# A change to a kernel

A Trainium2 kernel in Tile. Each change is traced through the code before it is run; then its result is given, and at the end why.

## The inputs

From the reference program:

~~~python
D_MODEL = 2048
BATCH = 1
SEQ = 512
DEPTH = 1
CHUNK = 64
EPS = 1e-6
HG_HEADS = 8
HG_KDIM = 128
HG_VDIM = 128
HG_KW = HG_HEADS * HG_KDIM
HG_VW = HG_HEADS * HG_VDIM
AT_HEADS = 8
AT_HDIM = 128
AT_W = AT_HEADS * AT_HDIM
BAND_CHUNKS = 9
REL_CLIP = 128
MIX_WIDTH = HG_VW + AT_W
IN_SPLITS = (HG_KW, HG_KW, HG_VW, HG_VW, AT_W, AT_W, AT_W)
IN_COLS = sum(IN_SPLITS)
D_FF = 5632
CONV_W = 3
kernel_name = "hybrid_hgrn2_chunkattn_convffn"
_drawn_inputs = setup_inputs
def setup_inputs(seed: int = 0) -> dict:
    key = jax.random.key(seed)
    ks = jax.random.split(key, 16)
    f32 = jnp.float32
    nrm = lambda k, shape, s: jax.random.normal(k, shape, f32) * s
    return {
        "x": nrm(ks[0], (BATCH, SEQ, D_MODEL), 1.0),
        "g_mix": 1.0 + nrm(ks[1], (DEPTH, D_MODEL), 0.02),
        "w_in": nrm(ks[2], (DEPTH, D_MODEL, IN_COLS), D_MODEL ** -0.5),
        "hg_lb": nrm(ks[3], (DEPTH + 1, HG_KW), 1.0),
        "hg_out_gain": 1.0 + nrm(ks[4], (DEPTH, HG_VW), 0.02),
        "q_gain": 1.0 + nrm(ks[5], (DEPTH, AT_HDIM), 0.02),
        "k_gain": 1.0 + nrm(ks[6], (DEPTH, AT_HDIM), 0.02),
        "rel_bias": nrm(ks[7], (DEPTH, AT_HEADS, 2 * REL_CLIP + 1), 0.1),
        "at_out_gain": 1.0 + nrm(ks[8], (DEPTH, AT_W), 0.02),
        "w_out": nrm(ks[9], (DEPTH, MIX_WIDTH, D_MODEL), MIX_WIDTH ** -0.5),
        "g_ffn": 1.0 + nrm(ks[10], (DEPTH, D_MODEL), 0.02),
        "w_up": nrm(ks[11], (DEPTH, D_MODEL, 2 * D_FF), D_MODEL ** -0.5),
        "conv_w": nrm(ks[12], (DEPTH, CONV_W, 2 * D_FF), CONV_W ** -0.5),
        "conv_b": nrm(ks[13], (DEPTH, 2 * D_FF), 0.02),
        "w_down": nrm(ks[14], (DEPTH, D_FF, D_MODEL), D_FF ** -0.5),
    }
def setup_inputs(seed=0):
    import zlib
    import numpy as np
    out = dict(_drawn_inputs(seed))
    spreads = {}
    factors = {'hg_out_gain': 84.957,
     'q_gain': 4.198,
     'k_gain': 4.667,
     'at_out_gain': 52.764,
     'g_ffn': 13.192,
     'conv_b': 12.95,
     'rel_bias': 3.009}
    for name, (base, spread) in spreads.items():
        noise = np.random.default_rng([zlib.crc32(name.encode()), seed]).standard_normal(out[name].shape)
        drawn = base * np.exp(spread * noise) if base else spread * noise
        out[name] = __import__('jax').numpy.asarray(drawn.astype(out[name].dtype))
    for name, factor in factors.items():
        out[name] = (out[name] * factor).astype(out[name].dtype)
    return out
~~~

## The kernel

This version passes the check below. Parts that the changes do not touch are left out, as marked.

~~~python
from contextlib import ExitStack
import concourse.bass as bass
import concourse.tile as tile
from concourse import mybir
from concourse.masks import make_identity
from concourse._compat import with_exitstack
F32 = mybir.dt.float32
F32R = mybir.dt.float32r
U8 = mybir.dt.uint8
AF = mybir.ActivationFunctionType
ALU = mybir.AluOpType
PSUM = bass.MemoryType.PSUM
P = 128
T = 512
KT = 16
NH = 8
NT = 4
EPS = 1e-6
NPAIR_FF = 44
N_WARM = 12
NGRP = 11
LEVELS = (64, 32, 16)
MASKED = ((16, 0, 16), (4, 0, 4), (8, 0, 4), (8, 4, 8), (2, 0, 2))
NM = 64 * len(MASKED)
EW = 639
NEG = -3.0e38
C_GMIX = 0
C_GFFN = C_GMIX + 16
C_LB0 = C_GFFN + 16
C_LB1 = C_LB0 + 8
C_HGAIN = C_LB1 + 8
C_ATGAIN = C_HGAIN + 8
C_QG = C_ATGAIN + 8
C_KG = C_QG + 1
C_CB = C_KG + 1
C_CW = C_CB + 88
NC = C_CW + 3 * 88
@with_exitstack
def block_kernel(ctx: ExitStack, tc: tile.TileContext, xT, wst, cols, bias_t, masks, yT):
    nc = tc.nc
    nc.scalar.preload_act_table_set("natural_log_exp_and_others")
    cst = ctx.enter_context(tc.tile_pool(name="cst", bufs=1))
    wp = ctx.enter_context(tc.tile_pool(name="wp", bufs=3))
    actp = ctx.enter_context(tc.tile_pool(name="actp", bufs=48))
    vop = ctx.enter_context(tc.tile_pool(name="vop", bufs=18))
    wkp = ctx.enter_context(tc.tile_pool(name="wkp", bufs=11))
    mvp = ctx.enter_context(tc.tile_pool(name="mvp", bufs=1))
    smp = ctx.enter_context(tc.tile_pool(name="smp", bufs=8))
    ps_mm = ctx.enter_context(tc.tile_pool(name="ps_mm", bufs=4, space=PSUM))
    ps_mx = ctx.enter_context(tc.tile_pool(name="ps_mx", bufs=4, space=PSUM))
    cnt = [0]
    def nm(s):
        cnt[0] += 1
        return f"{s}{cnt[0]}"
    def act_t():
        return actp.tile([P, T], F32R, tag="act", name=nm("act"))
    def vo_t():
        return vop.tile([P, T], F32, tag="vo", name=nm("vo"))
    def wk_t():
        return wkp.tile([P, T], F32, tag="wk", name=nm("wk"))
    def sm_t():
        return smp.tile([P, 8], F32, tag="sm", name=nm("sm"))
    def mm_t():
        return ps_mm.tile([P, T], F32, tag="mm", name=nm("mm"))
    def mx_t():
        return ps_mx.tile([P, T], F32, tag="mx", name=nm("mx"))
    V = nc.vector
    A = nc.scalar
    G = nc.gpsimd
    PE = nc.tensor
    def c3(ap, n):
        return ap.rearrange("p (a b) -> p a b", a=n)
    n_w = wst.shape[0]
    wstate = {"prep": 0, "use": 0}
    wq = []
    LOOK = 2
    def prep_w(n=1):
        i = wstate["prep"]
        if i >= n_w:
            return
        wstate["prep"] += 1
        raw = wp.tile([P, 1024], F32, tag="raw", name=nm("raw"))
        w = 1024 // n
        for j in range(n):
            nc.sync.dma_start(out=raw[:, j * w:(j + 1) * w], in_=wst[i][:, j * w:(j + 1) * w])
        hi = wp.tile([P, 1024], F32R, tag="whi", name=nm("whi"))
        lo = wp.tile([P, 1024], F32R, tag="wlo", name=nm("wlo"))
        for j in range(n):
            c = slice(j * w, (j + 1) * w)
            A.copy(out=hi[:, c], in_=raw[:, c])
        for j in range(n):
            c = slice(j * w, (j + 1) * w)
            V.tensor_tensor(out=lo[:, c], in0=raw[:, c], in1=hi[:, c].bitcast(F32), op=ALU.subtract)
        wq.append((hi, lo))
    def next_w():
        while len(wq) < 1 + LOOK and wstate["prep"] < n_w:
            prep_w()
        return wq.pop(0)
    def mm3(ps, sh, sl, mh, ml, start, stop):
        PE.matmul(ps, lhsT=sh, rhs=mh, start=start, stop=False)
        PE.matmul(ps, lhsT=sh, rhs=ml, start=False, stop=False)
        PE.matmul(ps, lhsT=sl, rhs=mh, start=False, stop=stop)
    colt = cst.tile([P, NC], F32, name="colt")
    gmx = cst.tile([P, KT], F32, name="gmx")
    xr = [vo_t() for _ in range(KT)]
    xh, xl = [], []
    def split_scaled(src, gcol, between=None):
        h = act_t()
        l = act_t()
        A.activation(h, src, AF.Copy, scale=gcol)
        if between:
            between()
        V.scalar_tensor_tensor(out=l, in0=src, scalar=gcol, in1=h.bitcast(F32), op0=ALU.mult, op1=ALU.subtract)
        return h, l
    def x_part(kt, between=None):
        h, l = split_scaled(xr[kt], gmx[:, kt:kt + 1], between)
        xh.append(h)
        xl.append(l)
    warm = cst.tile([P, P], F32, name="warm")
    V.memset(warm, 0.0)
    psw = mm_t()
    for i in range(N_WARM):
        PE.matmul(psw[:, 0:P], lhsT=warm, rhs=warm, start=True, stop=True)
    nc.sync.dma_start(out=gmx, in_=cols[:, C_GMIX:C_GMIX + KT])
    nc.sync.dma_start(out=xr[0], in_=xT[0])
    x_part(0, lambda: prep_w(2))
    nc.sync.dma_start(out=xr[1], in_=xT[1])
    x_part(1)
    for j in range(1, 3):
        nc.sync.dma_start(out=xr[2 * j], in_=xT[2 * j])
        prep_w()
        nc.sync.dma_start(out=xr[2 * j + 1], in_=xT[2 * j + 1])
    def col(i):
        return colt[:, i:i + 1]
    mask_t = cst.tile([P, NM], U8, name="mask_t")
    mask_eo = cst.tile([P, P], F32, name="mask_eo")
    kcol = cst.tile([P, 1], F32, name="kcol")
    def load_constants():
        nc.sync.dma_start(out=colt, in_=cols)
        mask_f = wk_t()
        nc.sync.dma_start(out=mask_f[:, :NM], in_=masks[:, :NM])
        V.tensor_copy(out=mask_t, in_=mask_f[:, :NM])
        nc.sync.dma_start(out=mask_eo, in_=masks[:, NM:])
        V.scalar_tensor_tensor(out=kcol, in0=col(C_QG), scalar=float(P) ** -0.5, in1=col(C_KG), op0=ALU.mult, op1=ALU.mult)
    ident = cst.tile([P, P], F32, name="ident")
    make_identity(nc, ident)
    one = cst.tile([P, 1], F32, name="one")
    V.memset(one, 1.0)
    epst = cst.tile([P, 1], F32, name="epst")
    V.memset(epst, EPS)
    on2048 = cst.tile([P, P], F32, name="on2048")
    G.memset(on2048, 1.0 / 2048)
    on1024 = cst.tile([P, P], F32, name="on1024")
    G.memset(on1024, 1.0 / 1024)
    on128 = cst.tile([P, P], F32, name="on128")
    G.memset(on128, 1.0 / 128)
    on1r = cst.tile([P, P], F32R, name="on1r")
    V.tensor_copy(out=on1r, in_=one.broadcast_to([P, P]))
    on128r = cst.tile([P, P], F32R, name="on128r")
    V.tensor_copy(out=on128r, in_=on128)
    rmask = cst.tile([P, T], F32, name="rmask")
    G.memset(rmask, 1.0)
    G.memset(c3(rmask, NT)[:, :, 0:1], 0.0)
    def rstd(r, ms):
        A.activation(r, ms, AF.Ln, bias=epst)
        A.activation(r, r, AF.Exp, scale=-0.5)
        t = wk_t()[:, :r.shape[1]]
        V.scalar_tensor_tensor(out=t, in0=ms, scalar=EPS, in1=r, op0=ALU.add, op1=ALU.mult)
        V.scalar_tensor_tensor(out=t, in0=t, scalar=-0.5, in1=r, op0=ALU.mult, op1=ALU.mult)
        V.scalar_tensor_tensor(out=r, in0=t, scalar=1.5, in1=r, op0=ALU.add, op1=ALU.mult)
    def wkr_t():
        return wkp.tile([P, T], F32R, tag="wk", name=nm("wkr"))
    def split_wk(src):
        h = wkr_t()
        l = wkr_t()
        A.copy(out=h, in_=src)
        V.tensor_tensor(out=l, in0=src, in1=h.bitcast(F32), op=ALU.subtract)
        return h, l
    def head_mean(ps, parts):
        PE.matmul(ps, lhsT=on128r, rhs=parts[0], start=True, stop=False)
        PE.matmul(ps, lhsT=on128r, rhs=parts[1], start=False, stop=True)
    lba = cst.tile([P, 8], F32, name="lba")
    lbb = cst.tile([P, 8], F32, name="lbb")
    lbd = cst.tile([P, 8], F32, name="lbd")
    def lower_bounds():
        l0 = colt[:, C_LB0:C_LB0 + 8]
        l1 = colt[:, C_LB1:C_LB1 + 8]
        m = sm_t()
        e0 = sm_t()
        e1 = sm_t()
        V.tensor_tensor(out=m, in0=l0, in1=l1, op=ALU.max)
        V.tensor_tensor(out=lba, in0=l0, in1=m, op=ALU.subtract)
        V.tensor_tensor(out=lbb, in0=l1, in1=m, op=ALU.subtract)
        A.activation(e0, lba, AF.Exp)
        A.activation(e1, lbb, AF.Exp)
        V.tensor_tensor(out=e0, in0=e0, in1=e1, op=ALU.add)
        A.activation(e0, e0, AF.Ln)
        V.tensor_tensor(out=lba, in0=lba, in1=e0, op=ALU.subtract)
        V.tensor_tensor(out=lbb, in0=lbb, in1=e0, op=ALU.subtract)
        V.tensor_tensor(out=lbd, in0=lbb, in1=lba, op=ALU.subtract)
    ssq = vo_t()
    R1 = cst.tile([P, T], F32, name="R1")
    r1c = cst.tile([P, NT], F32, name="r1c")
    def split(src):
        h = act_t()
        l = act_t()
        A.copy(out=h, in_=src)
        V.tensor_tensor(out=l, in0=src, in1=h.bitcast(F32), op=ALU.subtract)
        return h, l
    def sq_add(acc, src, first):
        if first:
            A.activation(acc, src, AF.Square)
        else:
            t = wk_t()
            A.activation(t, src, AF.Square)
            G.tensor_tensor(out=acc, in0=acc, in1=t, op=ALU.add)
    def finish_r1():
        ps = mm_t()
        PE.matmul(ps, lhsT=on2048, rhs=ssq, start=True, stop=True)
        ps2 = mm_t()
        for i in range(NT):
            PE.matmul(ps2[:, i:i + 1], lhsT=ssq[:, i * P:(i + 1) * P], rhs=on2048[:, 0:1], start=True, stop=True)
        rstd(r1c, ps2[:, 0:NT])
        rstd(R1, ps)
    gens = []
    def tick():
        for g in list(gens):
            try:
                next(g)
            except StopIteration:
                gens.remove(g)
    def drain():
        while gens:
            tick()
    def v_gemm(first=False):
        ps = [mx_t() if first else mm_t() for _ in range(NT)]
        for j in range(8):
            if first:
                if j >= 3:
                    nc.sync.dma_start(out=xr[2 * j], in_=xT[2 * j])
                    nc.sync.dma_start(out=xr[2 * j + 1], in_=xT[2 * j + 1])
                if j:
                    x_part(2 * j)
                    x_part(2 * j + 1)
            wh, wl = next_w()
            if j < 7:
                for k2 in range(2):
                    kt = 2 * j + k2
                    cs = slice(k2 * T, (k2 + 1) * T)
                    for i in range(NT):
                        ts_ = slice(i * P, (i + 1) * P)
                        mm3(ps[i], xh[kt][:, ts_], xl[kt][:, ts_], wh[:, cs], wl[:, cs], kt == 0, False)
                    if first:
                        sq_add(ssq, xr[kt], kt == 0)
                    tick()
            else:
                if first:
                    load_constants()
                    sq_add(ssq, xr[14], False)
                    sq_add(ssq, xr[15], False)
                for i in range(NT):
# ... lines 262 to 269 left out
    def v_evict(ps):
        out = []
        for i in range(NT):
            v = vo_t()
            if i % 2 == 0:
                V.tensor_scalar(out=v, in0=ps[i], scalar1=r1c[:, i:i + 1], scalar2=None, op0=ALU.mult)
            else:
                A.activation(v, ps[i], AF.Copy, scale=r1c[:, i:i + 1])
            out.append(v)
        return out
    def proj():
        ps = mm_t()
        for j in range(2):
            wh, wl = next_w()
            for k in range(8):
                kt = 8 * j + k
                cs = slice(k * P, (k + 1) * P)
                mm3(ps, wh[:, cs], wl[:, cs], xh[kt], xl[kt], kt == 0, kt == KT - 1)
                if k % 4 == 3:
                    tick()
        return ps
    def evict_r1(ps, alloc):
        x = alloc()
        V.tensor_tensor(out=x, in0=ps, in1=R1, op=ALU.mult)
        return x
    def log_sigmoid(x):
        t = wk_t()
        A.activation(t, x, AF.Abs)
        A.activation(t, t, AF.Exp, scale=-1.0)
        A.activation(t, t, AF.Ln, bias=one)
        V.scalar_tensor_tensor(out=t, in0=x, scalar=0.0, in1=t, op0=ALU.min, op1=ALU.subtract)
        return t
    def silu_in_place(x):
        s = log_sigmoid(x)
        A.activation(s, s, AF.Exp)
        G.tensor_tensor(out=x, in0=x, in1=s, op=ALU.mult)
    mixh, mixl = [None] * 16, [None] * 16
    def hg_mixer(h, vt, psf, psq, psg):
        hs = slice((h % 4) * P, (h % 4 + 1) * P)
# ... lines 309 to 312 left out
        ls = log_sigmoid(xf)
        V.tensor_tensor(out=xf, in0=ls, in1=xf, op=ALU.subtract)
        A.activation(xf, xf, AF.Exp, bias=bcol)
        k = xf
        yield
        V.tensor_scalar(out=ls, in0=ls, scalar1=dcol, scalar2=None, op0=ALU.add)
        t = wk_t()
        A.activation(t, ls, AF.Abs)
        A.activation(t, t, AF.Exp, scale=-1.0)
        A.activation(t, t, AF.Ln, bias=one)
        V.tensor_scalar(out=ls, in0=ls, scalar1=0.0, scalar2=acol, op0=ALU.max, op1=ALU.add)
        V.tensor_tensor(out=ls, in0=ls, in1=t, op=ALU.add)
# ... lines 325 to 328 left out
        yield
        def two(ap):
            return ap.rearrange("p (n two) -> p n two", two=2)
        k1 = wk_t()
# ... lines 333 to 336 left out
        A.copy(out=two(k1)[:, :, 1], in_=two(k)[:, :, 1])
# ... lines 338 to 340 left out
        V.tensor_tensor(out=u3, in0=b5[:, :, :, 2:4], in1=b5[:, :, :, 1:2].broadcast_to([P, NT, 32, 2]), op=ALU.subtract)
        A.activation(m3[:, :, 0:64], m3[:, :, 0:64], AF.Exp)
        V.tensor_tensor(out=u3, in0=u3, in1=q5[:, :, :, 2:4], op=ALU.mult)
        V.tensor_copy(out=m3[:, :, 64:P], in_=c3(q, NT)[:, :, 1:P:2])
# ... lines 345 to 347 left out
        A.copy(out=evp[:, 0:256], in_=ev)
        V.tensor_tensor(out=evp[:, 256:], in0=ev, in1=evp[:, 0:256].bitcast(F32), op=ALU.subtract)
# ... lines 350 to 353 left out
        V.tensor_tensor(out=kd3[:, 0:3], in0=b3[:, 0:3], in1=b3[:, 0:3, P - 1:P].broadcast_to([P, 3, P]), op=ALU.subtract)
# ... lines 355 to 359 left out
        def level_prep(hl):
            nb = T // (2 * hl)
            d = wk_t()
            d3, bb = d.rearrange("p (n h) -> p n h", n=nb), b.rearrange("p (n h) -> p n h", n=nb)
            V.tensor_tensor(out=d3, in0=bb, in1=bb[:, :, hl - 1:hl].broadcast_to([P, nb, 2 * hl]), op=ALU.subtract)
            d4, k4, q4 = [a.rearrange("p (n two h) -> p n two h", two=2, h=hl) for a in (d, k, q)]
            A.activation(d4[:, :, 0, :], d4[:, :, 0, :], AF.Exp, scale=-1.0)
            A.activation(d4[:, :, 1, :], d4[:, :, 1, :], AF.Exp)
            G.tensor_tensor(out=d4[:, :, 0, :], in0=d4[:, :, 0, :], in1=k4[:, :, 0, :], op=ALU.mult)
            V.tensor_tensor(out=d4[:, :, 1, :], in0=d4[:, :, 1, :], in1=q4[:, :, 1, :], op=ALU.mult)
            return d
# ... lines 371 to 373 left out
        at = wk_t()
        at3 = c3(at, NT)
        def place(mi, ps, p0, n):
            hl = MASKED[mi][0]
            mk = mask_t[:, mi * 64:(mi + 1) * 64].rearrange("p (n h) -> p n h", h=hl)
            for p in range(n):
                V.copy_predicated(at3[:, p0 + p].rearrange("p (n two h) -> p n two h", two=2, h=hl)[:, :, 1, :],
                                  mk, ps[:, p].rearrange("p (n h) -> p n h", h=hl))
# ... lines 382 to 384 left out
        V.tensor_tensor(out=at3[:, :, 0:P:2], in0=c3(pse[:, 0:256], NT),
                        in1=mask_eo[:, 0:64].unsqueeze(1).broadcast_to([P, NT, 64]), op=ALU.mult)
# ... lines 387 to 389 left out
        V.tensor_tensor(out=at3[:, :, 1:P:2], in0=psd[:, :, 64:P],
                        in1=mask_eo[:, 64:P].unsqueeze(1).broadcast_to([P, NT, 64]), op=ALU.mult)
# ... lines 392 to 396 left out
        V.tensor_copy(out=kn[:, 0:3 * P], in_=pskt[:, 0:3 * P])
        yield
        psl = None
        S = wk_t()
        for li, hl in enumerate(LEVELS):
            if li + 1 < len(LEVELS):
                dn = level_prep(LEVELS[li + 1])
            else:
# ... lines 405 to 410 left out
                m48 = mvp.tile([P, NT, 192], F32, tag="mv", name=nm("mv"))
# ... lines 412 to 456 left out
        for half in range(2):
# ... lines 458 to 475 left out
        psm = mx_t()
# ... lines 477 to 479 left out
        V.scalar_tensor_tensor(out=r, in0=pso, scalar=col(C_HGAIN + h), in1=r, op0=ALU.mult, op1=ALU.mult)
# ... lines 481 to 483 left out
    ssa = cst.tile([P, T], F32, name="ssa")
    def at_bias(h):
        bt = wk_t()
        nc.gpsimd.dma_start(out=bt, in_=bias_t[h])
        G.memset(bt[0:64, 448:512], NEG)
        return bt
    def at_mixer(h, vt, psq, psk, bt):
        hs = slice((h % 4) * P, (h % 4 + 1) * P)
        qh = evict_r1(psq, wk_t)
        kh = evict_r1(psk, wk_t)
        parts = []
# ... lines 495 to 517 left out
        def vor_t():
            return vop.tile([P, T], F32R, tag="vo", name=nm("vor"))
# ... lines 520 to 524 left out
        def scores(i):
# ... lines 526 to 530 left out
            else:
                mm3(pss[:, :n], qhi[:, c], qlo[:, c], khi[:, :n], klo[:, :n], True, True)
            s = wk_t()
            sm = sm_t()
            V.tensor_tensor(out=s[:, :n], in0=pss[:, :n], in1=bt[:, T - n:], op=ALU.add)
            V.tensor_reduce(out=sm[:, 0:1], in_=s[:, :n], axis=mybir.AxisListType.X, op=ALU.max, negate=True)
            A.activation(s[:, :n], s[:, :n], AF.Exp, bias=sm[:, 0:1], accum_out=sm[:, 1:2])
            V.reciprocal(out=sm[:, 2:3], in_=sm[:, 1:2])
            V.tensor_scalar(out=s[:, :n], in0=s[:, :n], scalar1=sm[:, 2:3], scalar2=None, op0=ALU.mult)
            return s
        def transposes(i, s):
            psp = mx_t()
            for j in range(i + 1):
                PE.transpose(out=psp[:, j * P:(j + 1) * P], in_=s[:, j * P:(j + 1) * P], identity=ident)
            for j in range(i + 1):
                src = psp[:, j * P:(j + 1) * P]
                if j == 3:
                    V.tensor_copy(out=pt3[:, 0:P], in_=src)
                else:
                    c = slice((i - j) * P, (i - j + 1) * P)
                    A.copy(out=pth[j][:, c], in_=src)
                    V.tensor_tensor(out=ptl[j][:, c], in0=src, in1=pth[j][:, c].bitcast(F32), op=ALU.subtract)
        ss = []
        for i in range(NT + 2):
            if i < NT:
                ss.append(scores(i))
            if i >= 2:
                transposes(i - 2, ss[i - 2])
            yield
        pso = mx_t()
        for j in range(3):
            c, n = slice(j * P, (j + 1) * P), T - j * P
            mm3(pso[:, j * P:], vhi[:, c], vlo[:, c], pth[j][:, :n], ptl[j][:, :n], j == 0, False)
        PE.matmul(pso[:, 3 * P:], lhsT=vt[3][:, hs], rhs=pt3[:, 0:P], start=False, stop=True)
        o = vo_t()
        A.activation(o, pso, AF.Copy, scale=col(C_ATGAIN + h))
        sq_add(ssa, pso, h == 0)
        oat[h] = o
    for blk in range(2):
        psv = v_gemm(first=(blk == 0))
        if blk:
            vt = v_evict(psv)
        for h in range(4 * blk, 4 * blk + 4):
# ... lines 574 to 578 left out
            pq = proj()
            pg = proj()
            g = hg_mixer(h, vt, pf, pq, pg)
            next(g)
            gens.append(g)
    for blk in range(2):
        vt = v_evict(v_gemm())
        for h in range(4 * blk, 4 * blk + 4):
# ... lines 587 to 590 left out
            next(g)
            gens.append(g)
    acc = [None] * KT
    def load_acc(c):
        if c < KT:
            acc[c] = vo_t()
            nc.gpsimd.dma_start(out=acc[c], in_=xT[c])
    def out_half(half, after):
        for c in range(KT):
            if half == 0:
                load_acc(c)
            wh, wl = next_w()
            ps = mm_t()
            for k in range(8):
                cs = slice(k * P, (k + 1) * P)
                m = half * 8 + k
                mm3(ps, wh[:, cs], wl[:, cs], mixh[m], mixl[m], k == 0, k == 7)
                if k == 3:
                    tick()
            tick()
            after(c, ps)
    def after_hg(c, ps):
        V.tensor_tensor(out=acc[c], in0=ps, in1=acc[c], op=ALU.add)
        if not gens:
            idle[0] += 1
            if idle[0] > 1:
                at_finish()
    idle = [0]
    def at_finish():
        if mixh[8] is None:
            psm = mx_t()
            PE.matmul(psm, lhsT=on1024, rhs=ssa, start=True, stop=True)
            r = wk_t()
            rstd(r, psm)
            for h in range(NH):
                V.tensor_tensor(out=oat[h], in0=oat[h], in1=r, op=ALU.mult)
                mixh[8 + h], mixl[8 + h] = split(oat[h])
    out_half(0, after_hg)
    drain()
    at_finish()
    hh, hl_ = [None] * KT, [None] * KT
    ss2 = ssa
    def after_at(c, ps):
        V.tensor_tensor(out=acc[c], in0=ps, in1=acc[c], op=ALU.add)
        hh[c], hl_[c] = split_scaled(acc[c], col(C_GFFN + c))
        sq_add(ss2, acc[c], c == 0)
    out_half(1, after_at)
    R2 = R1
    def finish_r2():
        psm = mx_t()
        PE.matmul(psm, lhsT=on2048, rhs=ss2, start=True, stop=True)
        rstd(R2, psm)
    def conv(ps, ct):
        u = wk_t()
        y = wk_t()
        V.tensor_tensor(out=u, in0=ps, in1=R2, op=ALU.mult)
        w = C_CW + 3 * ct
        A.activation(y, u, AF.Identity, bias=col(C_CB + ct), scale=col(w + 2))
        V.scalar_tensor_tensor(out=y[:, 1:], in0=u[:, :T - 1], scalar=col(w + 1), in1=y[:, 1:], op0=ALU.mult, op1=ALU.add)
        V.scalar_tensor_tensor(out=y[:, 2:], in0=u[:, :T - 2], scalar=col(w), in1=y[:, 2:], op0=ALU.mult, op1=ALU.add)
        return y
    def up_tile(first):
        ps = mm_t()
        for j in range(2):
            wh, wl = next_w()
            for k in range(8):
                kt = 8 * j + k
                cs = slice(k * P, (k + 1) * P)
                mm3(ps, wh[:, cs], wl[:, cs], hh[kt], hl_[kt], kt == 0, kt == KT - 1)
        if first:
            finish_r2()
        return ps
    def up_group(g):
        out = []
        for j in range(4 * g, 4 * g + 4):
            pa = up_tile(j == 0)
            ya = conv(pa, j)
            pg = up_tile(False)
            yg = conv(pg, NPAIR_FF + j)
            A.activation(yg, yg, AF.Silu)
            V.tensor_tensor(out=ya, in0=ya, in1=yg, op=ALU.mult)
            out.append(split(ya))
        return out
    def down_group(g, m):
        for c2 in range(8):
            wh, wl = next_w()
            for cc in range(2):
                c = 2 * c2 + cc
                parts = [slice(0, T)] if g < NGRP - 1 or c < KT - 1 else [slice(0, 256), slice(256, T)]
                pss = []
                for t in parts:
                    ps = mx_t()
                    pss.append(ps)
                    for k in range(4):
                        cs = slice((cc * 4 + k) * P, (cc * 4 + k + 1) * P)
                        mm3(ps[:, t], wh[:, cs], wl[:, cs], m[k][0][:, t], m[k][1][:, t], k == 0, k == 3)
                if g < NGRP - 1:
                    V.tensor_tensor(out=acc[c], in0=ps, in1=acc[c], op=ALU.add)
                    continue
                eng = nc.gpsimd if c < KT - 3 else nc.sync
                for t, ps in zip(parts, pss):
                    V.tensor_tensor(out=acc[c][:, t], in0=ps[:, t], in1=acc[c][:, t], op=ALU.add)
                    eng.dma_start(out=yT[c][:, t], in_=acc[c][:, t])
    prev = up_group(0)
    for g in range(1, NGRP):
        cur = up_group(g)
        down_group(g - 1, prev)
        prev = cur
    down_group(NGRP - 1, prev)
def _level_masks(np):
    m = np.zeros((P, len(MASKED) + 2, 64), np.float32)
    for li, (h, s0, s1) in enumerate(MASKED):
        up = [t for t in range(P) if (t // h) % 2 == 1]
        for i, t in enumerate(up):
            b = t // (2 * h)
            m[b * 2 * h + s0:b * 2 * h + s1, li, i] = 1
    for i in range(64):
        m[2 * i, -2, i] = 1
        m[2 * i:2 * i + 2, -1, i] = 1
    return m.reshape(P, NM + P)
def _tiles_ct(np, w):
    K, C = w.shape
    return w.reshape(2, 8, P, C // P, P).transpose(3, 0, 2, 1, 4).reshape(C // P, 2, P, 1024)
def _weight_stream(np, w_in, w_out, w_up, w_down):
    ct = _tiles_ct(np, w_in)
    hq, hf, hi, hg, aq, ak, av = [8 * i for i in range(7)]
    st = np.empty((408, P, 1024), np.float32)
    n = 0
    def put(a):
        nonlocal n
        a = a.reshape(-1, P, 1024)
        st[n:n + a.shape[0]] = a
        n += a.shape[0]
    def vblk(c0):
        w = w_in[:, c0:c0 + 512].reshape(8, 2, P, 512).transpose(0, 2, 1, 3)
        put(w)
    for blk in range(2):
        vblk(2048 + 512 * blk)
        for h in range(4 * blk, 4 * blk + 4):
            for s in (hf, hq, hg):
                put(ct[s + h])
    for blk in range(2):
        vblk(6144 + 512 * blk)
        for h in range(4 * blk, 4 * blk + 4):
            for s in (aq, ak):
                put(ct[s + h])
    for half in range(2):
        w = w_out[1024 * half:1024 * (half + 1)]
        put(w.reshape(8, P, 16, P).transpose(2, 1, 0, 3))
    cu = _tiles_ct(np, w_up)
    def up(g):
        for j in range(4 * g, 4 * g + 4):
            put(cu[j])
            put(cu[NPAIR_FF + j])
    def down(g):
        w = w_down[512 * g:512 * (g + 1)]
        put(w.reshape(4, P, 8, 2, P).transpose(2, 1, 3, 0, 4))
    up(0)
    for g in range(1, NGRP):
        up(g)
        down(g - 1)
    down(NGRP - 1)
    assert n == 408
    return st
def _colsT(np, a, n):
    return a.reshape(n, P).T
def kernel(x, g_mix, w_in, hg_lb, hg_out_gain, q_gain, k_gain, rel_bias, at_out_gain, w_out, g_ffn,
           w_up, conv_w, conv_b, w_down):
    import numpy as np
    import concourse.bacc as bacc
    from concourse.bass_utils import run_bass_kernel_spmd
    f = lambda a: np.asarray(a)
    x, g_mix, w_in, hg_lb, hg_out_gain, q_gain, k_gain, rel_bias, at_out_gain, w_out, g_ffn, w_up, conv_w, conv_b, w_down = map(
        f, (x, g_mix, w_in, hg_lb, hg_out_gain, q_gain, k_gain, rel_bias, at_out_gain, w_out, g_ffn, w_up, conv_w, conv_b, w_down))
    cols = np.empty((P, NC), np.float32)
    cols[:, C_GMIX:C_GMIX + 16] = _colsT(np, g_mix[0], 16)
    cols[:, C_GFFN:C_GFFN + 16] = _colsT(np, g_ffn[0], 16)
    cols[:, C_LB0:C_LB0 + 8] = _colsT(np, hg_lb[0], 8)
    cols[:, C_LB1:C_LB1 + 8] = _colsT(np, hg_lb[1], 8)
    cols[:, C_HGAIN:C_HGAIN + 8] = _colsT(np, hg_out_gain[0], 8)
    cols[:, C_ATGAIN:C_ATGAIN + 8] = _colsT(np, at_out_gain[0], 8)
    cols[:, C_QG] = q_gain[0]
    cols[:, C_KG] = k_gain[0]
    cols[:, C_CB:C_CB + 88] = _colsT(np, conv_b[0], 88)
    cols[:, C_CW:C_CW + 264] = conv_w[0].reshape(3, 88, P).transpose(2, 1, 0).reshape(P, 264)
    bias_e = np.empty((NH, EW), np.float32)
    bias_e[:, :384] = rel_bias[0][:, 256:257]
    bias_e[:, 384:] = rel_bias[0][:, 255:0:-1]
    bias_t = np.empty((NH, P, T), np.float32)
    for t in range(P):
        bias_t[:, t] = bias_e[:, P - 1 - t:P - 1 - t + T]
    arrays = {
        "xT": np.ascontiguousarray(x[0].T).reshape(KT, P, T),
        "wst": _weight_stream(np, w_in[0], w_out[0], w_up[0], w_down[0]),
        "cols": cols,
        "bias_t": bias_t,
        "masks": _level_masks(np),
    }
    nc = bacc.Bacc("TRN2", target_bir_lowering=False, num_devices=1)
    aps = {n: nc.dram_tensor(n, a.shape, mybir.dt.from_np(a.dtype), kind="ExternalInput").ap() for n, a in arrays.items()}
    yT = nc.dram_tensor("yT", (KT, P, T), F32, kind="ExternalOutput").ap()
    with tile.TileContext(nc) as tc:
        block_kernel(tc, aps["xT"], aps["wst"], aps["cols"], aps["bias_t"], aps["masks"], yT)
    r = run_bass_kernel_spmd(nc, [arrays], core_ids=[0])
    y = np.asarray(r.results[0]["yT"]).reshape(2048, T)
    return y.T.reshape(1, T, 2048)
~~~

## The check

Each version is built for the chip and then run in the instruction-level simulator with its race detector on. The run must end, and the outputs must be finite and agree with the reference within bounds. A version can fail by a data race, a semaphore race, a deadlock, NaN or inf, wrong values, a read of memory that it has not written, or a refusal by the build. The simulator fills memory that was never written with NaN and refuses most reads of bytes that still belong to an earlier tile. Tile gives a tile its slot at its first write; tiles of one tag take their slots in the order in which the code first writes them, while other ready work may be reordered; a deadlock over slots is found when the kernel is built.

## Change 1, to the kernel above

~~~diff
--- before.py
+++ after.py
@@ -6,6 +6,8 @@
 from concourse._compat import with_exitstack
 F32 = mybir.dt.float32
 F32R = mybir.dt.float32r
+F16 = mybir.dt.float16
+BF16 = mybir.dt.bfloat16
 U8 = mybir.dt.uint8
 AF = mybir.ActivationFunctionType
 ALU = mybir.AluOpType
@@ -19,7 +21,13 @@
 NPAIR_FF = 44
 N_WARM = 12
 NGRP = 11
+N_LEAD = 4
+H = 256
+BND = 16000.0
 LEVELS = (64, 32, 16)
+N_MIX = 144
+N_DOWN = N_MIX + 16 + 4 * (NPAIR_FF - N_LEAD)
+N_W = N_DOWN + 8 * NGRP
 MASKED = ((16, 0, 16), (4, 0, 4), (8, 0, 4), (8, 4, 8), (2, 0, 2))
 NM = 64 * len(MASKED)
 EW = 639
@@ -43,11 +51,13 @@
     wp = ctx.enter_context(tc.tile_pool(name="wp", bufs=3))
     actp = ctx.enter_context(tc.tile_pool(name="actp", bufs=48))
     vop = ctx.enter_context(tc.tile_pool(name="vop", bufs=18))
-    wkp = ctx.enter_context(tc.tile_pool(name="wkp", bufs=11))
-    mvp = ctx.enter_context(tc.tile_pool(name="mvp", bufs=1))
     smp = ctx.enter_context(tc.tile_pool(name="smp", bufs=8))
     ps_mm = ctx.enter_context(tc.tile_pool(name="ps_mm", bufs=4, space=PSUM))
     ps_mx = ctx.enter_context(tc.tile_pool(name="ps_mx", bufs=4, space=PSUM))
+    mixers = ctx.enter_context(ExitStack())
+    wkp = mixers.enter_context(tc.tile_pool(name="wkp", bufs=11))
+    mvp = mixers.enter_context(tc.tile_pool(name="mvp", bufs=1))
+    pools = {"wk": wkp}
     cnt = [0]
     def nm(s):
         cnt[0] += 1
@@ -57,7 +67,7 @@
     def vo_t():
         return vop.tile([P, T], F32, tag="vo", name=nm("vo"))
     def wk_t():
-        return wkp.tile([P, T], F32, tag="wk", name=nm("wk"))
+        return wkp.tile([P, T], F32, tag="wk", name=nm("wk")) if pools["wk"] else vo_t()
     def sm_t():
         return smp.tile([P, 8], F32, tag="sm", name=nm("sm"))
     def mm_t():
@@ -70,13 +80,12 @@
     PE = nc.tensor
     def c3(ap, n):
         return ap.rearrange("p (a b) -> p a b", a=n)
-    n_w = wst.shape[0]
-    wstate = {"prep": 0, "use": 0}
+    wstate = {"prep": 0, "end": N_MIX + 16}
     wq = []
     LOOK = 2
     def prep_w(n=1):
         i = wstate["prep"]
-        if i >= n_w:
+        if i >= wstate["end"]:
             return
         wstate["prep"] += 1
         raw = wp.tile([P, 1024], F32, tag="raw", name=nm("raw"))
@@ -93,7 +102,7 @@
             V.tensor_tensor(out=lo[:, c], in0=raw[:, c], in1=hi[:, c].bitcast(F32), op=ALU.subtract)
         wq.append((hi, lo))
     def next_w():
-        while len(wq) < 1 + LOOK and wstate["prep"] < n_w:
+        while len(wq) < 1 + LOOK and wstate["prep"] < wstate["end"]:
             prep_w()
         return wq.pop(0)
     def mm3(ps, sh, sl, mh, ml, start, stop):
@@ -156,6 +165,8 @@
     G.memset(on128, 1.0 / 128)
     on1r = cst.tile([P, P], F32R, name="on1r")
     V.tensor_copy(out=on1r, in_=one.broadcast_to([P, P]))
+    on1b = cst.tile([P, P], BF16, name="on1b")
+    V.tensor_copy(out=on1b, in_=one.broadcast_to([P, P]))
     on128r = cst.tile([P, P], F32R, name="on128r")
     V.tensor_copy(out=on128r, in_=on128)
     rmask = cst.tile([P, T], F32, name="rmask")
@@ -628,6 +639,12 @@
     out_half(0, after_hg)
     drain()
     at_finish()
+    mixers.close()
+    zp = ctx.enter_context(tc.tile_pool(name="zp", bufs=1))
+    urp = ctx.enter_context(tc.tile_pool(name="urp", bufs=4))
+    dgp = ctx.enter_context(tc.tile_pool(name="dgp", bufs=1))
+    cwp = ctx.enter_context(tc.tile_pool(name="cwp", bufs=3))
+    pools["wk"] = None
     hh, hl_ = [None] * KT, [None] * KT
     ss2 = ssa
     def after_at(c, ps):
@@ -640,63 +657,283 @@
         psm = mx_t()
         PE.matmul(psm, lhsT=on2048, rhs=ss2, start=True, stop=True)
         rstd(R2, psm)
-    def conv(ps, ct):
-        u = wk_t()
-        y = wk_t()
-        V.tensor_tensor(out=u, in0=ps, in1=R2, op=ALU.mult)
-        w = C_CW + 3 * ct
-        A.activation(y, u, AF.Identity, bias=col(C_CB + ct), scale=col(w + 2))
-        V.scalar_tensor_tensor(out=y[:, 1:], in0=u[:, :T - 1], scalar=col(w + 1), in1=y[:, 1:], op0=ALU.mult, op1=ALU.add)
-        V.scalar_tensor_tensor(out=y[:, 2:], in0=u[:, :T - 2], scalar=col(w), in1=y[:, 2:], op0=ALU.mult, op1=ALU.add)
+    def over_partitions(r, n):
+        t = sm_t()
+        V.tensor_reduce(out=t[:, 4:5], in_=r, axis=mybir.AxisListType.X, op=ALU.max)
+        dg = dgp.tile([P, P], BF16, tag="dg", name=nm("dg"))
+        A.activation(dg, ident, AF.Copy, scale=t[:, 4:5])
+        psm = mx_t()
+        PE.matmul(psm[:, 0:P], lhsT=on1b, rhs=dg, start=True, stop=True)
+        V.tensor_reduce(out=t[:, 0:1], in_=psm[:, 0:P], axis=mybir.AxisListType.X, op=ALU.max)
+        return t
+    def scale_of(m, bound):
+        V.tensor_scalar(out=m[:, 1:2], in0=m[:, 0:1], scalar1=1.01 / bound, scalar2=1e-30, op0=ALU.mult, op1=ALU.add)
+        V.reciprocal(out=m[:, 2:3], in_=m[:, 1:2])
+        return m
+    def junk_t():
+        return actp.tile([P, 1024], F16, tag="act", name=nm("junk"))
+    gs = cst.tile([P, KT], F32, name="gs")
+    inv_h = cst.tile([P, 1], F32, name="inv_h")
+    def scale_h():
+        g = colt[:, C_GFFN:C_GFFN + KT]
+        r = sm_t()
+        V.tensor_reduce(out=r[:, 0:1], in_=g, axis=mybir.AxisListType.X, op=ALU.max, apply_absolute_value=True)
+        m = scale_of(over_partitions(r[:, 0:1], 1), BND / 45.26)
+        V.tensor_copy(out=inv_h, in_=m[:, 1:2])
+        V.tensor_scalar(out=gs, in0=g, scalar1=m[:, 2:3], scalar2=None, op0=ALU.mult)
+    B11, B21, B22, T1, T2, T3, T4 = range(7)
+    thi, tlo = [None] * 8, [None] * 8
+    def t_prep(i):
+        z = zp.tile([P, 8, H], F32, tag="z", name=nm("z"))
+        c2 = lambda ap: ap.rearrange("p (a b) -> p a b", a=2)
+        V.scalar_tensor_tensor(out=z[:, 0:8:7, :], in0=c2(acc[i][:, :]), scalar=gs[:, i:i + 1], in1=c2(R2[:, :]), op0=ALU.mult, op1=ALU.mult)
+        V.scalar_tensor_tensor(out=z[:, 1:3, :], in0=c2(acc[i + 8][:, :]), scalar=gs[:, i + 8:i + 9], in1=c2(R2[:, :]), op0=ALU.mult, op1=ALU.mult)
+        b11, b21, b22, t1, t2, t3, t4, b12 = [z[:, j, :] for j in range(8)]
+        V.tensor_tensor(out=t1, in0=b11, in1=b12, op=ALU.subtract)
+        V.scalar_tensor_tensor(out=t2, in0=t1, scalar=-1.0, in1=b22, op0=ALU.mult, op1=ALU.subtract)
+        V.tensor_tensor(out=t3, in0=b22, in1=b12, op=ALU.subtract)
+        V.scalar_tensor_tensor(out=t4, in0=t2, scalar=-1.0, in1=b21, op0=ALU.mult, op1=ALU.subtract)
+        hs, ls = [], []
+        for o, n in ((0, 4), (4, 3)):
+            h = actp.tile([P, n, H], F16, tag="act", name=nm("th"))
+            l = actp.tile([P, n, H], F16, tag="act", name=nm("tl"))
+            A.copy(out=h, in_=z[:, o:o + n, :])
+            V.tensor_tensor(out=l, in0=z[:, o:o + n, :], in1=h, op=ALU.subtract)
+            hs += [h[:, j, :] for j in range(n)]
+            ls += [l[:, j, :] for j in range(n)]
+        thi[i], tlo[i] = hs, ls
+    def taps(u, ct, cw):
+        y = vo_t()
+        A.activation(y, u, AF.Identity, bias=col(C_CB + ct), scale=cw[:, 2:3])
+        V.scalar_tensor_tensor(out=y[:, 1:], in0=u[:, :T - 1], scalar=cw[:, 1:2], in1=y[:, 1:], op0=ALU.mult, op1=ALU.add)
+        V.scalar_tensor_tensor(out=y[:, 2:], in0=u[:, :T - 2], scalar=cw[:, 0:1], in1=y[:, 2:], op0=ALU.mult, op1=ALU.add)
         return y
-    def up_tile(first):
-        ps = mm_t()
-        for j in range(2):
+    ms, rms = [None] * NPAIR_FF, [None] * NGRP
+    def gated(j, ya, yg, junk, out=None):
+        m = actp.tile([P, T], F32, tag="act", name=nm("m")) if out is None else out
+        A.activation(yg, yg, AF.Silu)
+        V.tensor_tensor(out=m, in0=ya, in1=yg, op=ALU.mult)
+        if j % 4 == 0:
+            rms[j // 4] = mrp.tile([P, 4], F32, tag="rm", name=nm("rm"))
+        A.activation(junk, m, AF.Abs, accum_out=rms[j // 4][:, j % 4:j % 4 + 1])
+        ms[j] = m
+    groups = {}
+    def m_scale(g):
+        m = mrp.tile([P, 4], F32, tag="mg", name=nm("mg"))
+        t = scale_of(over_partitions(rms[g], 4), BND)
+        V.tensor_copy(out=m[:, 1:3], in_=t[:, 1:3])
+        groups[g] = (m, [None] * 4)
+    def m_split(j):
+        m, parts = groups[j // 4]
+        t = actp.tile([P, 1024], F16, tag="act", name=nm("mhl"))
+        A.activation(t[:, :T], ms[j], AF.Copy, scale=m[:, 2:3])
+        V.scalar_tensor_tensor(out=t[:, T:], in0=ms[j], scalar=m[:, 2:3], in1=t[:, :T], op0=ALU.mult, op1=ALU.subtract)
+        parts[j % 4] = t
+        ms[j] = None
+    todo, ready, later = [], [], []
+    def take(n_ahead):
+        while len(ready) < 1 + n_ahead and todo:
+            todo.pop(0)()
+        return ready.pop(0)
+    def ur_t():
+        return urp.tile([P, 1024], F32, tag="ur", name=nm("ur"))
+    def raw_t():
+        return wp.tile([P, 1024], F32, tag="raw", name=nm("raw"))
+    def load(t, i):
+        nc.sync.dma_start(out=t, in_=wst[i])
+        return t
+    def load_sum(t, i, k):
+        nc.sync.dma_start(out=t, in_=wst[i])
+        nc.gpsimd.dma_start(out=t, in_=wst[k], accum_op=ALU.add)
+        return t
+    n_split = [0]
+    def split16(x, s):
+        n_split[0] += 1
+        t = wp.tile([P, 2048], F16, tag=("whi", "wlo")[n_split[0] % 2], name=nm("whl"))
+        A.activation(t[:, 0:1024], x, AF.Copy, scale=s)
+        V.scalar_tensor_tensor(out=t[:, 1024:], in0=x, scalar=s, in1=t[:, 0:1024], op0=ALU.mult, op1=ALU.subtract)
+        return t
+    def abs_sums(r, tiles):
+        for k, t in enumerate(tiles):
+            A.activation(junk_t(), t, AF.Abs, accum_out=r[:, k:k + 1])
+    units = {}
+    def unit_loads(j):
+        u = units.setdefault(j, {})
+        i = N_MIX + 16 + 4 * (j - N_LEAD)
+        u.update(a22=load(ur_t(), i + 3), s1=load_sum(ur_t(), i + 2, i + 3), a11=load(ur_t(), i), a12=load(ur_t(), i + 1))
+    def unit_scale(j):
+        u = units[j]
+        r = sm_t()
+        abs_sums(r, [u[n] for n in ("a11", "a12", "a22", "s1")])
+        m = scale_of(over_partitions(r[:, 0:4], 4), BND)
+        V.tensor_tensor(out=m[:, 3:4], in0=m[:, 1:2], in1=inv_h, op=ALU.mult)
+        cw = cwp.tile([P, 2, 3], F32, tag="cw", name=nm("cw"))
+        w = C_CW + 3 * j
+        A.activation(cw, c3(colt[:, C_CW:C_CW + 3 * 88], 2)[:, :, 3 * j:3 * j + 3], AF.Copy, scale=m[:, 3:4])
+        u["s"], u["cw"] = m[:, 2:3], cw
+    def plan_unit(j):
+        u = units.setdefault(j, {})
+        def whl(n):
+            ready.append(split16(u[n], u["s"]))
+        def start():
+            if "s" not in u:
+                unit_scale(j)
+            whl("a22")
+        def s2():
+            V.tensor_tensor(out=u["a11"], in0=u["s1"], in1=u["a11"], op=ALU.add)
+            whl("a11")
+        def s4():
+            V.tensor_tensor(out=u["a12"], in0=u["a11"], in1=u["a12"], op=ALU.add)
+            whl("a12")
+            if j + 1 < NPAIR_FF:
+                unit_loads(j + 1)
+        def s3():
+            i = N_MIX + 16 + 4 * (j - N_LEAD)
+            u["s3"] = load_sum(raw_t(), i, i + 2)
+            whl("s3")
+        todo.extend([start, lambda: whl("a11"), lambda: whl("s1"), s2, lambda: whl("a12"), s4, s3])
+    def plan_downs(ds):
+        st = {}
+        def scale():
+            st["raw"] = [load(raw_t(), N_DOWN + 8 * g + c2) for g, c2 in ds]
+            r = sm_t()
+            abs_sums(r, st["raw"])
+            st["m"] = scale_of(over_partitions(r[:, 0:len(ds)], len(ds)), BND)
+        def one(k):
+            if k == 0:
+                scale()
+            ready.append((split16(st["raw"][k], st["m"][:, 2:3]), st["m"]))
+        todo.extend([lambda k=k: one(k) for k in range(len(ds))])
+    def product(ps, b):
+        t = take(3)
+        for k in range(8):
+            cs = slice(k * P, (k + 1) * P)
+            cl = slice(1024 + k * P, 1024 + (k + 1) * P)
+            mm3(ps, t[:, cs], t[:, cl], thi[k][b], tlo[k][b], k == 0, k == 7)
+        if later:
+            later.pop(0)()
+    def up_unit(j):
+        bank = [mm_t() for _ in range(4)]
+        z = zp.tile([P, 8, H], F32, tag="z", name=nm("z"))
+        s1, u2, v = z[:, 7, :], z[:, 4, :], z[:, 5:7, :]
+        two = lambda ap: ap.unsqueeze(1).broadcast_to([P, 2, H])
+        b = lambda i: c3(bank[i], 2)
+        product(bank[3][:, H:], T4)
+        product(bank[0][:, 0:H], B11)
+        A.copy(out=s1, in_=bank[0][:, 0:H])
+        product(bank[2][:, 0:H], T1)
+        product(bank[1][:, H:], T2)
+        product(bank[1][:, 0:H], B21)
+        V.tensor_tensor(out=z[:, 0:5:4, :], in0=b(1), in1=two(s1), op=ALU.add)
+        product(bank[3][:, 0:H], B22)
+        product(bank[2][:, H:], T3)
+        V.tensor_tensor(out=v, in0=b(2), in1=two(u2), op=ALU.add)
+        V.tensor_tensor(out=z[:, 1:3, :], in0=b(3), in1=v, op=ALU.add)
+        V.tensor_tensor(out=z[:, 3, :], in0=bank[2][:, H:], in1=v[:, 0, :], op=ALU.add)
+        cw = units.pop(j)["cw"]
+        zf = z.rearrange("p a b -> p (a b)")
+        ya = taps(zf[:, 0:T], j, cw[:, 0])
+        yg = taps(zf[:, T:2 * T], NPAIR_FF + j, cw[:, 1])
+        gated(j, ya, yg, zf[:, 0:T])
+    def lead_taps(j, u, out=None):
+        ys = [taps(u[e], ct, colt[:, C_CW + 3 * ct:C_CW + 3 * ct + 3]) for e, ct in enumerate((j, NPAIR_FF + j))]
+        gated(j, *ys, u[0], out=out)
+    def evict_r2(ps, out):
+        V.tensor_tensor(out=out, in0=ps, in1=R2, op=ALU.mult)
+        return out
+    def lead():
+        half = N_LEAD // 2
+        spare = [ssa, rmask]
+        n = 0
+        for j in range(half):
+            u = c3(ur_t(), 2)
+            for e in range(2):
+                ps = mm_t()
+                for h in range(2):
+                    wh, wl = next_w()
+                    for k in range(8):
+                        cs = slice(k * P, (k + 1) * P)
+                        kt = 8 * h + k
+                        mm3(ps, wh[:, cs], wl[:, cs], hh[kt], hl_[kt], kt == 0, kt == KT - 1)
+                        if n == 0 and k == 3:
+                            finish_r2()
+                    if n % 2 == 1:
+                        t_prep(n // 2)
+                    n += 1
+                evict_r2(ps, u[:, e])
+            lead_taps(j, [u[:, 0], u[:, 1]], spare[j])
+        unit_loads(N_LEAD)
+        pss = [mm_t() for _ in range(2 * half)]
+        for i in range(8):
             wh, wl = next_w()
-            for k in range(8):
-                kt = 8 * j + k
-                cs = slice(k * P, (k + 1) * P)
-                mm3(ps, wh[:, cs], wl[:, cs], hh[kt], hl_[kt], kt == 0, kt == KT - 1)
-        if first:
-            finish_r2()
-        return ps
-    def up_group(g):
-        out = []
-        for j in range(4 * g, 4 * g + 4):
-            pa = up_tile(j == 0)
-            ya = conv(pa, j)
-            pg = up_tile(False)
-            yg = conv(pg, NPAIR_FF + j)
-            A.activation(yg, yg, AF.Silu)
-            V.tensor_tensor(out=ya, in0=ya, in1=yg, op=ALU.mult)
-            out.append(split(ya))
-        return out
-    def down_group(g, m):
-        for c2 in range(8):
-            wh, wl = next_w()
-            for cc in range(2):
-                c = 2 * c2 + cc
-                parts = [slice(0, T)] if g < NGRP - 1 or c < KT - 1 else [slice(0, 256), slice(256, T)]
-                pss = []
-                for t in parts:
-                    ps = mx_t()
-                    pss.append(ps)
-                    for k in range(4):
-                        cs = slice((cc * 4 + k) * P, (cc * 4 + k + 1) * P)
-                        mm3(ps[:, t], wh[:, cs], wl[:, cs], m[k][0][:, t], m[k][1][:, t], k == 0, k == 3)
-                if g < NGRP - 1:
-                    V.tensor_tensor(out=acc[c], in0=ps, in1=acc[c], op=ALU.add)
-                    continue
-                eng = nc.gpsimd if c < KT - 3 else nc.sync
-                for t, ps in zip(parts, pss):
-                    V.tensor_tensor(out=acc[c][:, t], in0=ps[:, t], in1=acc[c][:, t], op=ALU.add)
-                    eng.dma_start(out=yT[c][:, t], in_=acc[c][:, t])
-    prev = up_group(0)
-    for g in range(1, NGRP):
-        cur = up_group(g)
-        down_group(g - 1, prev)
-        prev = cur
-    down_group(NGRP - 1, prev)
+            for e, kt in enumerate((i, i + 8)):
+                for c in range(2 * half):
+                    cs = slice((4 * e + c) * P, (4 * e + c + 1) * P)
+                    mm3(pss[c], wh[:, cs], wl[:, cs], hh[kt], hl_[kt], i + e == 0, i + e == 8)
+            if i % 2 == 1:
+                t_prep(4 + i // 2)
+            if i == 4:
+                unit_scale(N_LEAD)
+        us = [evict_r2(ps, actp.tile([P, T], F32, tag="act", name=nm("u"))) for ps in pss]
+        later.extend([lambda j=j: lead_taps(half + j, us[2 * j:2 * j + 2]) for j in range(half)])
+    def down(g, c2):
+        t, sw = take(3)
+        mg, parts = groups[g]
+        inv = sw[:, 3:4]
+        V.tensor_tensor(out=inv, in0=sw[:, 1:2], in1=mg[:, 1:2], op=ALU.mult)
+        for cc in range(2):
+            c = 2 * c2 + cc
+            last = g == NGRP - 1
+            ps = mx_t()
+            cuts = [slice(0, T)] if not last or c < KT - 1 else [slice(0, H), slice(H, T)]
+            pss = [ps] if len(cuts) == 1 else [ps, mx_t()]
+            for ps, ts_ in zip(pss, cuts):
+                for k in range(4):
+                    cs = slice((cc * 4 + k) * P, (cc * 4 + k + 1) * P)
+                    cl = slice(1024 + (cc * 4 + k) * P, 1024 + (cc * 4 + k + 1) * P)
+                    m = parts[k]
+                    mm3(ps[:, ts_], t[:, cs], t[:, cl], m[:, ts_], m[:, T + ts_.start:T + ts_.stop], k == 0, k == 3)
+            eng = nc.gpsimd if c < KT - 3 else nc.sync
+            for ps, ts_ in zip(pss, cuts):
+                V.scalar_tensor_tensor(out=acc[c][:, ts_], in0=ps[:, ts_], scalar=inv, in1=acc[c][:, ts_], op0=ALU.mult, op1=ALU.add)
+                if last:
+                    eng.dma_start(out=yT[c][:, ts_], in_=acc[c][:, ts_])
+    mrp = ctx.enter_context(tc.tile_pool(name="mrp", bufs=2))
+    steps = []
+    queue = [(g, c2) for g in range(NGRP) for c2 in range(8)]
+    done = 0
+    for j in range(N_LEAD, NPAIR_FF):
+        steps.append(j)
+        plan_unit(j)
+        n = 0 if j == 4 else 3 if j < 7 else 2
+        ds = queue[done:done + n]
+        done += n
+        for k in range(0, len(ds), 2):
+            plan_downs(ds[k:k + 2])
+        steps += ds
+    for k in range(done, len(queue), 2):
+        plan_downs(queue[k:k + 2])
+    steps += queue[done:]
+    gate_taps = colt[:, C_CW + 3 * (NPAIR_FF + N_LEAD):C_CW + 3 * 88]
+    A.activation(gate_taps, gate_taps, AF.Copy, scale=-1.0)
+    scale_h()
+    lead()
+    for st in steps:
+        if isinstance(st, tuple):
+            down(*st)
+            continue
+        up_unit(st)
+        if st == N_LEAD:
+            m_scale(0)
+            for j in range(4):
+                m_split(j)
+        elif st % 4 == 3:
+            g = st // 4
+            later.append(lambda g=g: (m_scale(g), m_split(4 * g)))
+            later.extend([lambda j=j: m_split(j) for j in range(4 * g + 1, 4 * g + 4)])
+        if st == NPAIR_FF - 1:
+            while later:
+                later.pop(0)()
 def _level_masks(np):
     m = np.zeros((P, len(MASKED) + 2, 64), np.float32)
     for li, (h, s0, s1) in enumerate(MASKED):
@@ -714,7 +951,7 @@
 def _weight_stream(np, w_in, w_out, w_up, w_down):
     ct = _tiles_ct(np, w_in)
     hq, hf, hi, hg, aq, ak, av = [8 * i for i in range(7)]
-    st = np.empty((408, P, 1024), np.float32)
+    st = np.zeros((N_W, P, 1024), np.float32)
     n = 0
     def put(a):
         nonlocal n
@@ -738,19 +975,26 @@
         w = w_out[1024 * half:1024 * (half + 1)]
         put(w.reshape(8, P, 16, P).transpose(2, 1, 0, 3))
     cu = _tiles_ct(np, w_up)
-    def up(g):
-        for j in range(4 * g, 4 * g + 4):
-            put(cu[j])
-            put(cu[NPAIR_FF + j])
-    def down(g):
+    def down(g, c2, m):
         w = w_down[512 * g:512 * (g + 1)]
-        put(w.reshape(4, P, 8, 2, P).transpose(2, 1, 3, 0, 4))
-    up(0)
-    for g in range(1, NGRP):
-        up(g)
-        down(g - 1)
-    down(NGRP - 1)
-    assert n == 408
+        put(w.reshape(4, P, 8, 2, P).transpose(2, 1, 3, 0, 4)[c2:c2 + m])
+    assert n == N_MIX
+    for j in range(N_LEAD // 2):
+        put(cu[j])
+        put(cu[NPAIR_FF + j])
+    lead = [c for j in range(N_LEAD // 2, N_LEAD) for c in (j, NPAIR_FF + j)]
+    for i in range(8):
+        for e, kt in enumerate((i, i + 8)):
+            w = w_up.reshape(KT, P, 2 * NPAIR_FF, P)[kt][:, lead]
+            st[n, :, 512 * e:512 * (e + 1)] = w.reshape(P, -1)
+        n += 1
+    assert n == N_MIX + 16
+    for j in range(N_LEAD, NPAIR_FF):
+        put(cu[j])
+        put(cu[NPAIR_FF + j])
+    for g in range(NGRP):
+        down(g, 0, 8)
+    assert n == N_W
     return st
 def _colsT(np, a, n):
     return a.reshape(n, P).T
~~~

### Trace

1. The diff, in order.
 - Constants: F16, BF16, N_LEAD=4, H=256, N_MIX=144, N_DOWN=320, N_W=408.
 - Pools: `wkp` and `mvp` move into a `mixers` stack; `wk_t` falls back to `vo_t`.
 - Weights: `prep_w`/`next_w` stop at 160. New tile `on1b`.
 - After `at_finish()`: `mixers.close()`, then `zp`, `urp`, `dgp`, `cwp`, later `mrp`.
 - FFN: replaced by a 7-product scheme in fp16 high/low pairs, with run-time scales, a lead of four pairs, and planned downs.
 - Host: stream order for w_up and w_down.

2. Stream counts. Mixers: 2·(8+24)+2·(8+16)=112, plus 32 for w_out, is 144. Lead: 2 pairs·4 tiles + 8 = 16, so 160. Units: 40·4=160, so 320. Downs: 88, so 408. Every assert holds. `lead()` calls `next_w` 8+8 times, so `wq` ends empty.

3. Is the product algebra right with only additions on weights? The tiles of unit j are A11, A12 (value) and A21, A22 (gate). `load_sum(…, i + 2, i + 3)` gives s1=A21+A22; s2=s1+A11; s4=s2+A12; s3=A11+A21. In `t_prep`, t1=B11−B12, t2=−t1−B22, t3=B22−B12, t4=−t2−B21. With the gate rows taken as negated, the usual seven-product form has S1'=−s1, T1'=−t1, S2'=−s2, T2'=−t2, so s1·t1 and s2·t2 are right. S4'=A12+s2, and A11−A21' equals s3. The product A22·T4 enters with plus.
 `z[:, 0:5:4, :]` gives z0=P2+P1=C11 and z4=P6+P1=U2. v is P5+U2 and P7+U2. `z[:, 1:3, :]` gives C12 and C21, and z3=P7+U2+P5=C22. The gate comes out negated. The line `A.activation(gate_taps, gate_taps, AF.Copy, scale=-1.0)` covers gate columns from j=4 up, so the taps restore the sign; the bias is untouched, and lead gates 0..3 keep their taps.

4. Do queue and products agree? `todo` gives a22, a11, s1, s2, a12, s4, s3; `up_unit` consumes T4, B11, T1, T2, B21, B22, T3. They match. a11 is split before s2 overwrites it, and a12 before s4. `z[:, 0:8:7, :]` holds B11 and B12 at 0 and 7; the high/low lists cover indices 0..3 and 4..6.

5. PSUM. Two products share a bank: bank 3 has T4 at H:, then B22 at 0:H with start=True. The Trainium skill's PSUM page says `first_mm` clears written bits over the bank, not the data. The first group is complete by then, so its sum stays. Banks 1 and 2 run the same way. In the lead, four interleaved groups have four `mm` banks, start at i+e=0, stop only at i=7, e=1. Each vector add reads one PSUM operand and one SBUF operand.

6. Scales. `over_partitions` puts each partition's maximum on a bf16 diagonal, multiplies by ones and takes the maximum; bf16 rounding below 1% is covered by 1.01. `t[:, 4:5]`, `[:, 0:1]`, 1, 2 and 3 are each written before their reads. For h, |x·R2|≤45.26, so scaled B stays below 15842 and T4, four terms, below 63370, under the fp16 maximum 65504. Weights are bounded by absolute row sums, so elements are far below 16000. Rescaling is `m[:, 1:2]`·`inv_h` in the taps and `sw[:, 1:2]`·`mg[:, 1:2]` in `down`. The residue halves keep about 22 bits.

7. Slots of "act", 48. After `out_half(1)`: hh/hl take 32. `t_prep(0..3)` take 16, exactly 48; `lead_taps` 0 and 1 write to `ssa` and `rmask`, no slot. `t_prep(4)` at i=1 follows matmuls that end hh/hl 0, 8, 1, 9: 8 freed, 4 taken. At i=4, 20 have been freed, 8 taken, and 4 junk tiles fit. Afterwards 32 stay, and 16 serve us, m, parts and junk; a middle group needs about 4 parts, 4 m and junk.
 Is `ssa` overwritten while still needed? `finish_r2` at n==0 reads it before `lead_taps(0)`.

8. Slots of "vo", 18. acc takes 16; ya and yg take 2. `sq_add` and `rstd` need one each at a time, and each is released before the next pair requires it. No step holds three.

9. "ur", 4: two lead tiles, then a22, s1, a11, a12 of unit 4; the last two wait on lead readers already written. `unit_loads(j + 1)` runs in `s4` after the last split of all four, so their releases do not wait on later code. "raw" 3: s3 plus two downs. "whi"/"wlo": six slots, with at most four ready and one in use. "sm", 8: the unit's m plus two or three down scales plus a short-lived r. "z": one slot, its readers are the taps and the Abs before the next unit.

10. Order of downs. After j=5 and 6 three each, then two: group 0 ends after unit 7. Group 1's four `later` entries pop in the first products of unit 8, before (1,0). Middle groups repeat that. Through j=43, 6+2·37=80 downs are queued; `later` is flushed right after `up_unit(43)`, before the last two of them, then group 10 runs. Unit 4 pops both `lead_taps` before `m_scale(0)`. `mrp` is bound before `lead()`. "rm" and "mg" each have at most two live.

11. Does `load_sum` race? The second DMA accumulates onto the first's bytes; the DMA page says an accumulate must wait for the earlier DMA's semaphore. Both name the same tile t, so Tile's write-after-write dependency supplies that wait. Accumulation is issued from gpsimd, as that page requires.

12. Space, bytes. wp 36864, actp 98304, vop 36864, smp 256: 172288. Visible cst 12420+256+64+4=12744. Mixers 22528+3072=25600; replacements 8192+16384+256+72+64=24968, smaller. The peak is 210632 against about 208 KiB, short of padding and any hidden tiles; growth over the passing code is 324. The new pools open after the top of the stack closed, and no `wk` tile is first written later since `pools["wk"] = None`.

13. at_mixer, scores and v_gemm are partly unseen, and the diff alters there only which stack owns the pools. New operands: fp16 matmuls into fp32 PSUM, fp32 accumulator outputs beside fp16 junk; no printed rule forbids them.

14. Weighing: no certain fault was met. The riskiest new access is the accumulate DMA on `s1`/`s3`, closed by the shared tile; next is the exact fill of 48 "act" slots, closed by hh/hl releases before `t_prep(4)`. What remains is a builder check or the last bytes of space. The forecast is a pass.

Verdict before the run: it passes the check (chance of passing: 80 in 100).

### Result

The version passed the check. It also gave the right result on a Trainium2 chip.

## Why change 1 passed

A near version deadlocked:

~~~text
DeadlockException: Deadlock detected!
Tile ur1393_7792 (needed by I-7877, InstTensorTensor from kernel.py::842) is waiting for a slot of tag 'ur' of pool 'urp' (bufs=4); all of that tag's slots are held by ur1389_7783, ur1390_7785, ur1391_7788, ur1392_7790.
Tile z1444_8107 (needed by I-8108, InstTensorScalarPtr from kernel.py::689) is waiting for a slot of tag 'z' of pool 'zp' (bufs=1); all of that tag's slots are held by z1432_8030.
Tile mm1452_8135 (needed by I-8145, InstMatmult from kernel.py::109) is waiting for a slot of tag 'mm' of pool 'ps_mm' (bufs=4); all of that tag's slots are held by mm1394_7793, mm1408_7878, mm1425_7969, mm1437_8046.
[cut]
~~~

From that version to this one:

~~~diff
--- before.py
+++ after.py
@@ -710,5 +710,5 @@
         return y
     ms, rms = [None] * NPAIR_FF, [None] * NGRP
-    def gated(j, ya, yg, out=None):
+    def gated(j, ya, yg, junk, out=None):
         m = actp.tile([P, T], F32, tag="act", name=nm("m")) if out is None else out
         A.activation(yg, yg, AF.Silu)
@@ -716,5 +716,5 @@
         if j % 4 == 0:
             rms[j // 4] = mrp.tile([P, 4], F32, tag="rm", name=nm("rm"))
-        A.activation(junk_t()[:, :T], m, AF.Abs, accum_out=rms[j // 4][:, j % 4:j % 4 + 1])
+        A.activation(junk, m, AF.Abs, accum_out=rms[j // 4][:, j % 4:j % 4 + 1])
         ms[j] = m
     groups = {}
@@ -835,8 +835,8 @@
         ya = taps(zf[:, 0:T], j, cw[:, 0])
         yg = taps(zf[:, T:2 * T], NPAIR_FF + j, cw[:, 1])
-        gated(j, ya, yg)
+        gated(j, ya, yg, zf[:, 0:T])
     def lead_taps(j, u, out=None):
         ys = [taps(u[e], ct, colt[:, C_CW + 3 * ct:C_CW + 3 * ct + 3]) for e, ct in enumerate((j, NPAIR_FF + j))]
-        gated(j, *ys, out=out)
+        gated(j, *ys, u[0], out=out)
     def evict_r2(ps, out):
         V.tensor_tensor(out=out, in0=ps, in1=R2, op=ALU.mult)
@@ -863,4 +863,5 @@
                 evict_r2(ps, u[:, e])
             lead_taps(j, [u[:, 0], u[:, 1]], spare[j])
+        unit_loads(N_LEAD)
         pss = [mm_t() for _ in range(2 * half)]
         for i in range(8):
@@ -914,8 +915,8 @@
         plan_downs(queue[k:k + 2])
     steps += queue[done:]
+    gate_taps = colt[:, C_CW + 3 * (NPAIR_FF + N_LEAD):C_CW + 3 * 88]
+    A.activation(gate_taps, gate_taps, AF.Copy, scale=-1.0)
     scale_h()
-    unit_loads(N_LEAD)
     lead()
-    A.activation(colt[:, C_CW + 3 * (NPAIR_FF + N_LEAD):C_CW + 3 * 88], colt[:, C_CW + 3 * (NPAIR_FF + N_LEAD):C_CW + 3 * 88], AF.Copy, scale=-1.0)
     for st in steps:
         if isinstance(st, tuple):
~~~

The easiest place to break was the order of first writes under tag `ur`, four slots. Here `lead()` first writes its own two `ur_t()` tiles. Their last accesses (the taps, and the Abs that overwrites `u[0]`) are already written when `unit_loads(N_LEAD)` takes a22, s1, a11 and a12, so the last two wait only on work that can finish.

The near version called `unit_loads(N_LEAD)` before `lead()`. Its four tiles are the ur1389, ur1390, ur1391 and ur1392 of the message. They are released only by unit 4's work, after the lead. The lead's first tile, ur1393, needed by the TensorTensor I-7877 (`evict_r2`), therefore gets no slot. Without that eviction the `mm` banks fill. The held z1432 is likely `t_prep(2)`, whose `act` tiles queue behind the `junk_t()` of `lead_taps(0)`.

The rule, from the stated Tile behaviour and the message: tiles of one tag take slots in code order, and a slot frees only after its last access, read or write.

The negation of `gate_taps` also moved before `lead()`. `unit_scale(N_LEAD)` copies unit 4's taps inside `lead()`, so the old place would have left its gate sign wrong (not run).

The trace in hindsight. Step 9 decided it: "two lead tiles, then a22, s1, a11, a12 of unit 4".

Step 6's "elements are far below 16000" holds for the drawn normal weights, but its row sums cover only a11, a12, a22 and s1; s4=s1+a11+a12 has a worst-case bound of 48000, still under 65504. Its figures 15842 and 63370 leave out the bf16 rounding that 1.01 has to cover; with it the bounds are 16000 and 64000, also under 65504.

Step 9 is false where z's "readers are the taps and the Abs": `A.activation(junk, m, AF.Abs, ...)` writes `zf[:, 0:T]`, after m has consumed both taps.

Step 3 never checked the negation against `unit_scale(N_LEAD)`; `gate_taps` before `lead()` closes that.

Step 7's "about 4 parts, 4 m and junk" was an estimate and step 12 left out padding and could not see the lines left out; the pass settles both, and the builder doubt of steps 13 and 14.

To carry over. When loads are hoisted ahead of a phase that draws on the same pool tag, count that tag's slots in code order and check that no held tile whose slot the phase needs waits for a reader written after the phase. Check too that an in-place edit of constants precedes every early copy of them.
